# Layer-norm statistics and the normalisation tail of the conv layer: late sums accumulated in PSUM, z tiles interleaved, and the centre / scale / split order on the Vector engine rewritten

A Trainium2 kernel in Tile, reviewed for correctness before it was run.

## The reference

~~~python
import math
import jax
import jax.numpy as jnp
from jax import lax
import numpy as np
D_MODEL = 1024
BATCH = 1
SEQ = 128
DEPTH = 2
DEC_BATCH = 1
DEC_SEQ = 512
PAST_LEN = 128
GRID_W = 64
N_MIXERS = 2
N_CONV_LAYERS = (DEPTH + 1) // 2
N_SSD_LAYERS = DEPTH // 2
CONV_WIDTH = 2 * D_MODEL
CONV_K = 31
SSD_INNER = 2 * D_MODEL
SSD_HEAD_DIM = 64
SSD_HEADS = SSD_INNER // SSD_HEAD_DIM
SSD_GROUPS = 4
D_STATE = 128
SSD_CONV_K = 5
CHUNK = 128
XBC_DIM = SSD_INNER + 2 * SSD_GROUPS * D_STATE
SSD_PROJ_DIM = SSD_INNER + XBC_DIM + 2 * SSD_HEADS
EPS = 1e-6
kernel_name = 'conv_ssd_hybrid_diffusion_step'
def rms_norm(x, g):
    xf = x.astype(jnp.float32)
    y = xf * lax.rsqrt(jnp.mean(xf * xf, axis=-1, keepdims=True) + EPS)
    return (y * g.astype(jnp.float32)).astype(x.dtype)
def layer_norm(x, g, b):
    xf = x.astype(jnp.float32)
    mu = jnp.mean(xf, axis=-1, keepdims=True)
    xc = xf - mu
    var = jnp.mean(xc * xc, axis=-1, keepdims=True)
    y = xc * lax.rsqrt(var + EPS) * g.astype(jnp.float32) + b.astype(jnp.float32)
    return y.astype(x.dtype)
def depthwise_conv(x, w, b):
    k = w.shape[0]
    y = lax.conv_general_dilated(x, w[:, None, :], window_strides=(1,), padding=[(k // 2, k // 2)],
                                 dimension_numbers=('NWC', 'WIO', 'NWC'), feature_group_count=x.shape[-1])
    return y + b
def adaln_params(cond, w, b):
    m = jax.nn.silu(cond) @ w + b
    return jnp.split(m, 3, axis=-1)
def conformer_branch(h, on_grid, w_in, b_in, w_dw, b_dw, ln_g, ln_b, w_out):
    u = h @ w_in + b_in
    a, a_gate, z = jnp.split(u, 3, axis=-1)
    v = a * jax.nn.sigmoid(a_gate)
    nb, length, e = v.shape
    if on_grid:
        rows = length // GRID_W
        v = v.reshape(nb * rows, GRID_W, e)
    v = depthwise_conv(v, w_dw, b_dw).reshape(nb, length, e)
    v = jax.nn.silu(layer_norm(v, ln_g, ln_b))
    return (v * jax.nn.silu(z)) @ w_out
def ssd_scan(x, dt, a_neg, bm, cm, h0):
    f32 = jnp.float32
    b, l, nh, p = x.shape
    g, n = bm.shape[2], bm.shape[3]
    r = nh // g
    c = l // CHUNK
    xdt = (x.astype(f32) * dt[..., None]).reshape(b, c, CHUNK, g, r, p)
    la = jnp.moveaxis((dt * a_neg).reshape(b, c, CHUNK, g, r), 2, -1)
    a_cum = jnp.cumsum(la, axis=-1)
    bc = bm.astype(f32).reshape(b, c, CHUNK, g, n)
    cc = cm.astype(f32).reshape(b, c, CHUNK, g, n)
    lower = jnp.tril(jnp.ones((CHUNK, CHUNK), dtype=bool))
    seg = a_cum[..., :, None] - a_cum[..., None, :]
    decay_mat = jnp.exp(jnp.where(lower, seg, -jnp.inf))
    cb = jnp.einsum('bclgn,bcsgn->bcgls', cc, bc)
    y_diag = jnp.einsum('bcgrls,bcsgrp->bclgrp', cb[:, :, :, None] * decay_mat, xdt)
    decay_to_end = jnp.exp(a_cum[..., -1:] - a_cum)
    chunk_states = jnp.einsum('bcsgn,bcgrs,bcsgrp->bcgrpn', bc, decay_to_end, xdt)
    chunk_decay = jnp.exp(a_cum[..., -1])
    def step(state, inp):
        dec, st = inp
        return state * dec[..., None, None] + st, state
    h0g = h0.astype(f32).reshape(b, g, r, p, n)
    final, prev = lax.scan(step, h0g, (jnp.moveaxis(chunk_decay, 1, 0), jnp.moveaxis(chunk_states, 1, 0)))
    prev = jnp.moveaxis(prev, 0, 1)
    y_off = jnp.einsum('bclgn,bcgrpn,bcgrl->bclgrp', cc, prev, jnp.exp(a_cum))
    y = (y_diag + y_off).reshape(b, l, nh, p)
    return y, final.reshape(b, nh, p, n)
def ssd_branch(h, h0_f, h0_b, w_in, w_conv, b_conv, dt_bias_f, dt_bias_b, a_log_f, a_log_b, d_skip, norm_g, w_out):
    f32 = jnp.float32
    b, l, _ = h.shape
    u = h @ w_in
    z, xbc, dt_raw = jnp.split(u, [SSD_INNER, SSD_INNER + XBC_DIM], axis=-1)
    xbc = jax.nn.silu(depthwise_conv(xbc, w_conv, b_conv))
    xs, bm, cm = jnp.split(xbc, [SSD_INNER, SSD_INNER + SSD_GROUPS * D_STATE], axis=-1)
    xs = xs.reshape(b, l, SSD_HEADS, SSD_HEAD_DIM)
    bm = bm.reshape(b, l, SSD_GROUPS, D_STATE)
    cm = cm.reshape(b, l, SSD_GROUPS, D_STATE)
    dtr_f, dtr_b = jnp.split(dt_raw.astype(f32), 2, axis=-1)
    dt_f = jax.nn.softplus(dtr_f + dt_bias_f.astype(f32))
    dt_b = jax.nn.softplus(dtr_b + dt_bias_b.astype(f32))
    a_f = -jnp.exp(a_log_f.astype(f32))
    a_b = -jnp.exp(a_log_b.astype(f32))
    y_f, s_f = ssd_scan(xs, dt_f, a_f, bm, cm, h0_f)
    flip = lambda t: jnp.flip(t, axis=1)
    y_b, s_b = ssd_scan(flip(xs), flip(dt_b), a_b, flip(bm), flip(cm), h0_b)
    y = y_f + flip(y_b) + d_skip.astype(f32)[:, None] * xs.astype(f32)
    y = y.reshape(b, l, SSD_INNER) * jax.nn.silu(z.astype(f32))
    y = rms_norm(y.reshape(b, l, SSD_GROUPS, SSD_INNER // SSD_GROUPS),
                 norm_g.reshape(SSD_GROUPS, SSD_INNER // SSD_GROUPS)).reshape(b, l, SSD_INNER)
    return y.astype(h.dtype) @ w_out, s_f, s_b
def setup_inputs(seed: int = 0) -> dict:
    key = jax.random.key(seed)
    ks = jax.random.split(key, 32)
    f32 = jnp.float32
    nc, ns = N_CONV_LAYERS, N_SSD_LAYERS
    def nrm(k, shape, s):
        return jax.random.normal(k, shape, f32) * s
    def dt_bias(k):
        dt = jnp.exp(jax.random.uniform(k, (ns, SSD_HEADS), f32, math.log(1e-3), math.log(1e-1)))
        return dt + jnp.log(-jnp.expm1(-dt))
    state_shape = (DEC_BATCH, ns, SSD_HEADS, SSD_HEAD_DIM, D_STATE)
    return {
        'x_prompt': nrm(ks[0], (BATCH, SEQ, D_MODEL), 1.0),
        'x_sample': nrm(ks[1], (DEC_BATCH, DEC_SEQ, D_MODEL), 1.0),
        'state_fwd': nrm(ks[2], state_shape, 0.5),
        'state_bwd': nrm(ks[3], state_shape, 0.5),
        'c': nrm(ks[4], (DEC_BATCH, D_MODEL), 1.0),
        'c_ctx': nrm(ks[5], (D_MODEL,), 1.0),
        'ada_w': nrm(ks[6], (DEPTH, D_MODEL, 3 * D_MODEL), 0.5 * D_MODEL ** -0.5),
        'ada_b': nrm(ks[7], (DEPTH, 3 * D_MODEL), 0.02),
        'norm_g': 1.0 + nrm(ks[8], (DEPTH, D_MODEL), 0.1),
        'conv_w_in': nrm(ks[9], (nc, D_MODEL, 3 * CONV_WIDTH), D_MODEL ** -0.5),
        'conv_b_in': nrm(ks[10], (nc, 3 * CONV_WIDTH), 0.02),
        'conv_w_dw': nrm(ks[11], (nc, CONV_K, CONV_WIDTH), CONV_K ** -0.5),
        'conv_b_dw': nrm(ks[12], (nc, CONV_WIDTH), 0.02),
        'conv_ln_g': 1.0 + nrm(ks[13], (nc, CONV_WIDTH), 0.1),
        'conv_ln_b': nrm(ks[14], (nc, CONV_WIDTH), 0.02),
        'conv_w_out': nrm(ks[15], (nc, CONV_WIDTH, D_MODEL), CONV_WIDTH ** -0.5),
        'ssd_w_in': nrm(ks[16], (ns, D_MODEL, SSD_PROJ_DIM), D_MODEL ** -0.5),
        'ssd_w_conv': nrm(ks[17], (ns, SSD_CONV_K, XBC_DIM), SSD_CONV_K ** -0.5),
        'ssd_b_conv': nrm(ks[18], (ns, XBC_DIM), 0.02),
        'ssd_dt_bias_f': dt_bias(ks[19]),
        'ssd_dt_bias_b': dt_bias(ks[20]),
        'ssd_a_log_f': jnp.log(jax.random.uniform(ks[21], (ns, SSD_HEADS), f32, 1.0, 16.0)),
        'ssd_a_log_b': jnp.log(jax.random.uniform(ks[22], (ns, SSD_HEADS), f32, 1.0, 16.0)),
        'ssd_d': 1.0 + nrm(ks[23], (ns, SSD_HEADS), 0.1),
        'ssd_norm_g': 1.0 + nrm(ks[24], (ns, SSD_INNER), 0.1),
        'ssd_w_out': nrm(ks[25], (ns, SSD_INNER, D_MODEL), SSD_INNER ** -0.5),
        'final_norm_g': 1.0 + nrm(ks[26], (D_MODEL,), 0.1),
    }
def reference(x_prompt, x_sample, state_fwd, state_bwd, c, c_ctx, ada_w, ada_b, norm_g,
              conv_w_in, conv_b_in, conv_w_dw, conv_b_dw, conv_ln_g, conv_ln_b, conv_w_out,
              ssd_w_in, ssd_w_conv, ssd_b_conv, ssd_dt_bias_f, ssd_dt_bias_b, ssd_a_log_f, ssd_a_log_b,
              ssd_d, ssd_norm_g, ssd_w_out, final_norm_g):
    yp = x_prompt
    ys = x_sample
    cond_ctx = c_ctx[None, None, :]
    cond_lat = c[:, None, :]
    new_f = []
    new_b = []
    for i in range(DEPTH):
        j = i // N_MIXERS
        sh_p, sc_p, gt_p = adaln_params(cond_ctx, ada_w[i], ada_b[i])
        sh_s, sc_s, gt_s = adaln_params(cond_lat, ada_w[i], ada_b[i])
        hp = rms_norm(yp, norm_g[i]) * (1.0 + sc_p) + sh_p
        hs = rms_norm(ys, norm_g[i]) * (1.0 + sc_s) + sh_s
        if i % N_MIXERS == 0:
            cw = (conv_w_in[j], conv_b_in[j], conv_w_dw[j], conv_b_dw[j], conv_ln_g[j], conv_ln_b[j], conv_w_out[j])
            out_p = conformer_branch(hp, False, *cw)
            out_s = conformer_branch(hs, True, *cw)
        else:
            sw = (ssd_w_in[j], ssd_w_conv[j], ssd_b_conv[j], ssd_dt_bias_f[j], ssd_dt_bias_b[j],
                  ssd_a_log_f[j], ssd_a_log_b[j], ssd_d[j], ssd_norm_g[j], ssd_w_out[j])
            zero_state = jnp.zeros((yp.shape[0], SSD_HEADS, SSD_HEAD_DIM, D_STATE), jnp.float32)
            out_p, s_f, s_b = ssd_branch(hp, zero_state, zero_state, *sw)
            out_s, _, _ = ssd_branch(hs, state_fwd[:, j], state_bwd[:, j], *sw)
            new_f.append(s_f)
            new_b.append(s_b)
        yp = yp + gt_p * out_p
        ys = ys + gt_s * out_s
    y_prompt = rms_norm(yp, final_norm_g)
    y_sample = rms_norm(ys, final_norm_g)
    new_state_fwd = jnp.stack(new_f, axis=1).astype(x_prompt.dtype)
    new_state_bwd = jnp.stack(new_b, axis=1).astype(x_prompt.dtype)
    return (y_prompt, y_sample, new_state_fwd, new_state_bwd)
_drawn_inputs = setup_inputs
def setup_inputs(seed=0):
    import zlib
    import numpy as np
    out = dict(_drawn_inputs(seed))
    spreads = {}
    factors = {'conv_b_in': 8.0, 'conv_b_dw': 6.715, 'conv_ln_b': 8.0, 'ssd_d': 5.682}
    for name, (base, spread) in spreads.items():
        noise = np.random.default_rng([zlib.crc32(name.encode()), seed]).standard_normal(out[name].shape)
        drawn = base * np.exp(spread * noise) if base else spread * noise
        out[name] = jnp.asarray(drawn.astype(out[name].dtype))
    for name, factor in factors.items():
        out[name] = (out[name] * factor).astype(out[name].dtype)
    return out
~~~

## The kernel before

This version passed the check below.

Parts that the change does not touch are left out, as marked.

~~~python
from contextlib import ExitStack
import concourse.bass as bass
import concourse.tile as tile
from concourse import mybir
from concourse._compat import with_exitstack
F32 = mybir.dt.float32
F32R = mybir.dt.float32r
I32 = mybir.dt.int32
AF = mybir.ActivationFunctionType
ALU = mybir.AluOpType
P = 128
NT = 640
NP = 128
HN = 320
KD = 8
EPS = 1e-6
CK = 31
NH = 32
NG = 4
PW = 642
_C = {}
_n = 0
# ... lines 23 to 28 left out
NCST = _n
# ... lines 30 to 34 left out
def trunk(ctx: ExitStack, tc: tile.TileContext, a: dict):
    nc = tc.nc
    PSUM = bass.MemoryType.PSUM
    gp = ctx.enter_context(tc.tile_pool(name="gp", bufs=1))
    dr = ctx.enter_context(tc.tile_pool(name="dr", bufs=1, space=bass.MemoryType.DRAM))
    V, S, G, T = nc.vector, nc.scalar, nc.gpsimd, nc.tensor
    cst = gp.tile([P, NCST], F32, name="cst")
# ... lines 42 to 49 left out
    ones = gp.tile([P, P], F32, name="ones")
    V.memset(ones, 1.0)
    junk = gp.tile([P, 1], F32, name="junk1")
    epsb = gp.tile([P, 1], F32, name="epsb")
    V.memset(epsb, EPS)
    x = []
    for k in range(KD):
        x.append(gp.tile([P, NT], F32, name=f"x{k}"))
    def split_w(src, n, sub, pool=gp, bufs=(2, 3, 3)):
        wf = pool.tile([P, 1024], F32, tag="wf", bufs=bufs[0], name="wf")
        nc.sync.dma_start(out=wf[:, :n], in_=src)
        wh = pool.tile([P, 1024], F32R, tag="wh", bufs=bufs[1], name="wh")
        S.copy(out=wh[:, :n], in_=wf[:, :n])
        wl = pool.tile([P, 1024], F32R, tag="wl", bufs=bufs[2], name="wl")
# ... lines 64 to 66 left out
    ap = ap_ctx.enter_context(tc.tile_pool(name="ap", bufs=1))
    scz = ap.tile([P, KD, 32], F32, name="scz")
    V.memset(scz, 0.0)
    S.activation(out=scz[:, :, 0:2], in_=c("cond", 0, 16).rearrange("p (k c) -> p k c", c=2), func=AF.Silu)
    S.activation(out=junk, in_=scz[:, 0, 0:1], func=AF.Sqrt, scale=0.0, bias=epsb)
    mod = [gp.tile([P, 12, 2, 2], F32, name=f"mod{l}") for l in range(2)]
    def shift(l, k, cd):
# ... lines 74 to 83 left out
    def ada_products(ws, ps):
# ... lines 85 to 87 left out
        row = ap.tile([P, 256], F32, tag="ada_row", bufs=2, name="ada_row")
# ... lines 89 to 102 left out
    gsc = [gp.tile([P, KD, 2], F32, name=f"gsc{l}") for l in range(2)]
    def ada_scale(l, k):
        V.tensor_scalar(out=gsc[l][:, k, :], in0=mod[l][:, k, 1], scalar1=1.0, scalar2=c(f"ng{l}", k), op0=ALU.add, op1=ALU.mult)
    EVEN = ((0, HN, 0), (HN, NT, 0))
    ODD = ((0, 384, 0), (384, NT, 128))
    def dense(ps, wh, wl, wcol, hi, lo, first, last, banks=EVEN):
        ws, wls = wh[:, wcol : wcol + 128], wl[:, wcol : wcol + 128]
        for n, (w, h) in enumerate(((ws, hi), (wls, hi), (ws, lo))):
            for b, (t0, t1, at) in enumerate(banks):
                T.matmul(ps[:, b, at : at + t1 - t0], lhsT=w, rhs=h[:, t0:t1], start=first and n == 0, stop=last and n == 2)
    def dense_all(ps, wh, wl, tiles, wofs, banks=EVEN):
        nk = len(tiles)
        for b, (t0, t1, at) in enumerate(banks):
            for k, (hi, lo) in enumerate(tiles):
                ws, wls = wh[:, wofs[k] : wofs[k] + 128], wl[:, wofs[k] : wofs[k] + 128]
                for n, (w, t) in enumerate(((ws, hi), (ws, lo), (wls, hi))):
                    T.matmul(ps[:, b, at : at + t1 - t0], lhsT=w, rhs=t[:, t0:t1], start=k == 0 and n == 0, stop=k == nk - 1 and n == 2)
    SEGS = ((0, slice(0, 64)), (1, slice(64, HN)))
    def halves(t):
        return t.rearrange("p (b n) -> p b n", b=2)
    def gated_residual(l, m, ps):
        for cd, sl in SEGS:
            xv = halves(x[m])[:, :, sl]
            V.scalar_tensor_tensor(out=xv, in0=ps[:, :, sl], scalar=gain(l, m, cd), in1=xv, op0=ALU.mult, op1=ALU.add)
    FIVE = tuple((ch * 128, 128) for ch in range(5))
    def column_sums(ps, tiles, parts=FIVE):
# ... lines 129 to 136 left out
    QN = 160
    def quarter_sums(ps, t, first, last):
        for q in range(4):
            T.matmul(ps[q * 32 : q * 32 + 32, :], lhsT=ones[:, 0:32], rhs=t[:, q * QN : q * QN + QN], start=first, stop=last)
    def quarter_rstd(ps, n, rqt):
        r = rqt("rq")
# ... lines 143 to 145 left out
    def quarter_spread(ps, r):
        for q in range(4):
            T.matmul(ps[:, q // 2, q % 2 * QN : q % 2 * QN + QN], lhsT=eye[:, 32 * q : 32 * q + 1].broadcast_to([P, P]), rhs=r, start=True, stop=True)
        return ps[:, :, 0:HN]
    def hbuf(name, dt=F32R):
        return gp.tile([P, NT], dt, tag="hT", bufs=16, name=name)
    def modulate(l, k, t, o, sub=V, act=False):
        hi, lo = hbuf("h_hi"), hbuf("h_lo")
        for cd, sl in SEGS:
            tv = halves(t)[:, :, sl]
            ov, hv = (halves(z)[:, :, sl] if l == 0 else halves(z[:, 0:NP] if cd == 0 else z[:, NP:NT]) for z in (o, hi))
            sc, sh = gsc[l][:, k, cd : cd + 1], shift(l, k, cd)
            S.activation(out=hv, in_=tv, func=AF.Identity, scale=sc, bias=sh)
            if act:
                S.activation(out=ov, in_=tv, func=AF.Identity, scale=sc, bias=sh)
            else:
                V.tensor_scalar(out=ov, in0=tv, scalar1=sc, scalar2=sh, op0=ALU.mult, op1=ALU.add)
        sub.tensor_sub(out=lo, in0=o, in1=hi.bitcast(F32))
        return hi, lo
    def keep_order(begun):
        prev = {}
        for ins in nc.cur_bb.bb.instructions[begun:]:
            e = str(ins.engine)
            if e in prev:
                tc.add_manual_dep(ins, prev[e], mybir.DependencyInfo(mybir.DependencyClass.NoSync, mybir.DependencyReason.DATA), reason="order")
# ... lines 171 to 174 left out
    pp = pa_ctx.enter_context(tc.tile_pool(name="l0ps", bufs=1, space=PSUM))
    def mm(name):
        return pp.tile([P, 2, 512], F32, tag="mm", bufs=2, name=name)
    tm_ctx = ctx.enter_context(ExitStack())
    tmp = tm_ctx.enter_context(tc.tile_pool(name="tm", bufs=1))
    cst0.append(tmp.tile([P, NCST0], F32, name="cst0"))
    px_ctx = ExitStack()
    px = px_ctx.enter_context(tc.tile_pool(name="xps", bufs=1, space=PSUM))
    with tc.tile_pool(name="sp", bufs=1) as sp, tc.tile_pool(name="sps", bufs=1, space=PSUM) as sps:
        def stt(name):
            return sp.tile([P, NT], F32, tag="st", bufs=11, name=name)
        def wat(name):
            return sp.tile([P, 1024], F32, tag="wa", bufs=12, name=name)
        def ada(k):
            ada_block(*ada_load(0, k, wat, 4), sps.tile([P, 512], F32, tag="ada", bufs=2, name="ada"))
            ada_scale(0, k)
        def product(k, xr):
            h.append(modulate(0, k, xr[k], stt("modo"), V, k % 2 == 1))
            for (g, ps), (wh, wl) in zip(first, wfirst):
                dense(ps, wh, wl, k * 128, *h[k], k == 0, k == 7)
        for k in range(KD):
            nc.sync.dma_start(out=x[k], in_=a["x"][:, k, :])
        rps = px.tile([P, 2, 512], F32, tag="x", bufs=1, name="rps")
        with tc.high_priority(offset=1000):
            for k in range(KD):
                sq = stt("rms_sq")
                S.activation(out=sq, in_=x[k], func=AF.Square)
                quarter_sums(rps[:, 0, 320:480], sq, k == 0, k == KD - 1)
            pr0 = quarter_spread(rps, quarter_rstd(rps[:, 0, 320:480], 1024, lambda name: sp.tile([P, QN], F32, name=name)))
            rs0 = stt("rs0")
            S.copy(out=halves(rs0), in_=pr0)
        S.activation(out=junk, in_=rs0[:, 0:1], func=AF.Sigmoid)
        wfirst = []
        for k, (g, where) in enumerate(((16, {}), (0, {}), (17, dict(pool=sp, bufs=(1, 1, 1))))):
            ada(k)
            wfirst.append(split_w(a["w_in1"][g], 1024, G, **where))
        first = [(16, mm("u16_")), (0, mm("u0_")), (17, px.tile([P, 2, 512], F32, tag="x", bufs=1, name="u17_"))]
        nc.sync.dma_start(out=cst0[0], in_=a["cst"][:, NCST : NCST + NCST0])
        xr = []
        for k in range(KD):
            if k < 5:
                ada(k + 3)
            xr.append(stt("xr"))
            V.tensor_mul(out=halves(xr[k]), in0=halves(x[k]), in1=halves(rs0) if k else pr0)
            product(k, xr)
    with tc.tile_pool(name="l0", bufs=1) as lp:
        def cs(name, dt=F32):
            return lp.tile([P, NT], dt, tag="cs", bufs=32, name=name)
        ssum = lp.tile([P, 2 * QN], F32, name="ssum")
        Z_AT = {3: (0, 1), 5: (2, 3), 7: (4, 5), 9: (6, 7), 11: (8, 9), 13: (10, 11)}
        Z_END = range(12, 16)
        order = [1]
        for i in range(16):
            order += [18 + i, 2 + i] * (i < 14) + [32 + j for j in Z_AT.get(i, ())]
        order += [32 + j for j in Z_END]
        ahead = []
        def in_tile(mt):
            while len(ahead) < 2 and order:
                m = order.pop(0)
                ahead.append((m, split_w(a["w_in1"][m], 1024, G)))
            m, (wh, wl) = ahead.pop(0)
            assert m == mt
            ps = mm(f"u{mt}_")
            dense_all(ps, wh, wl, h, [k * 128 for k in range(KD)])
            return ps
        cv = [None] * 16
        eb = []
        for i in range(3):
            t = lp.tile([P, 2, 30], F32, name=f"eb{i}")
            G.memset(t, 0.0)
            eb.append(t)
        def sigmoid(i, psg):
            sg = tmp.tile([P, NT], F32, tag="tm", bufs=2, name="sg")
            S.activation(out=halves(sg), in_=psg[:, :, 0:HN], func=AF.Sigmoid, bias=c("b_in", 16 + i))
            return sg
        def gate(i, sg, psa):
            v = tmp.tile([P, NT], F32, tag="v", bufs=4, name="v")
            V.scalar_tensor_tensor(out=halves(v), in0=psa[:, :, 0:HN], scalar=c("b_in", i), in1=halves(sg), op0=ALU.add, op1=ALU.mult)
            return i, v
        def w_dw(i, tap):
            return c("w_dw", i * CK + tap)
        def rows(t):
            return t.rearrange("p (r w) -> p r w", w=64)
        def conv(items, npool, final=False):
            order = sorted((t for t in range(CK) if t != 15), key=lambda t: -abs(t - 15))
            late, taps = order[:npool], order[npool:]
            accs = [cvp.tile([P, 1024], F32, tag="cva", bufs=2, name="cva")[:, 0:NT] for _ in items]
            for (i, v), acc in zip(items, accs):
                S.activation(out=acc, in_=v, func=AF.Identity, scale=w_dw(i, 15), bias=c("b_dw", i))
                if final:
                    G.memset(cv[i], 0.0)
            for tap in taps:
                d = tap - 15
                lo, hi = max(0, -d), min(64, 64 - d)
                for (i, v), acc in zip(items, accs):
                    V.scalar_tensor_tensor(out=rows(acc)[:, :, lo:hi], in0=rows(v)[:, :, lo + d : hi + d], scalar=w_dw(i, tap), in1=rows(acc)[:, :, lo:hi], op0=ALU.mult, op1=ALU.add)
            for (i, v), acc in zip(items, accs):
                out = cv[i]
                e = eb[i % 3]
                S.copy(out=e[:, 0, 14:29], in_=v[:, HN : HN + 15])
                S.copy(out=e[:, 1, 0:15], in_=v[:, 49:64])
                oa = out[:, 49:64]
                seam = bass.AP(tensor=oa.tensor, offset=oa.offset, ap=[list(oa.ap[0]), [HN - 49, 2], [1, 15]])
                ea = e[:, :, :]
                win = bass.AP(tensor=ea.tensor, offset=ea.offset, ap=[list(ea.ap[0]), [30, 2], [1, 15], [1, 15]])
                wa = w_dw(i, 16)
                wv = bass.AP(tensor=wa.tensor, offset=wa.offset, ap=[list(wa.ap[0]), [-16, 2], [1, 15], [0, 15]])
                pr = lp.tile([P, 2, 15, 15], F32, tag="pr", bufs=1, name="seam")
                G.tensor_tensor(out=pr, in0=win, in1=wv, op=ALU.mult)
                for a0, a1, n in ((0, 8, 7), (0, 4, 4), (0, 2, 2), (0, 1, 1)):
                    G.tensor_add(out=pr[:, :, a0 : a0 + n, :], in0=pr[:, :, a0 : a0 + n, :], in1=pr[:, :, a1 : a1 + n, :])
                if final:
                    G.tensor_add(out=seam, in0=seam, in1=pr[:, :, 0, :])
                tps = []
                for tap in late:
                    d = tap - 15
                    lo, hi = max(0, -d), min(64, 64 - d)
                    tp = lp.tile([P, 10, 52], F32, tag="tp", bufs=3, name="tp")
                    S.activation(out=tp[:, :, 0 : hi - lo], in_=rows(v)[:, :, lo + d : hi + d], func=AF.Copy, scale=w_dw(i, tap))
                    tps.append((tp, lo, hi))
                if not final:
                    S.copy(out=out, in_=acc)
                for tp, lo, hi in tps:
                    G.tensor_add(out=rows(out)[:, :, lo:hi], in0=rows(out)[:, :, lo:hi], in1=tp[:, :, 0 : hi - lo])
                if final:
                    V.tensor_add(out=out, in0=out, in1=acc)
                else:
                    G.tensor_add(out=seam, in0=seam, in1=pr[:, :, 0, :])
        def ln_sums(i, ps):
            sq = tmp.tile([P, NT], F32, tag="tm", bufs=2, name="sq")
            S.activation(out=sq, in_=cv[i], func=AF.Square)
            for t, s in ((cv[i], 0), (sq, QN)):
                quarter_sums(ps[:, s : s + QN], t, True, True)
            if i:
                V.tensor_add(out=ssum, in0=ssum, in1=ps[:, 0 : 2 * QN])
            else:
                V.tensor_copy(out=ssum, in_=ps[:, 0 : 2 * QN])
        sz = [None] * 16
        def side(i):
            ps = mm("side")
            row = None
            if loaded:
                l, b, ws = loaded.pop(0)
                row = ada_products(ws, ps[:, 0, :])
            if i >= 0:
                ln_sums(i, ps[:, 1, :])
            if late:
                loaded.append(ada_load(*late.pop(0), cst_w, 2))
            return row and (l, b, row)
        def turned(sd, ps):
            if sd:
                l, b, row = sd
                ada_turn(row, ps[:, 0, HN : HN + 4])
                return lambda: ada_bias(l, b, ps[:, 0, HN : HN + 4])
            return lambda: None
        def gated(i):
            psg = in_tile(16 + i)
            sg = sigmoid(i, psg)
            sd = side(i - 6)
            psa = in_tile(i)
            bias = turned(sd, psa)
            item = gate(i, sg, psa)
            bias()
            return item
        def z_tile(j):
            ps = in_tile(32 + j)
            sz[j] = cs(f"sz{j}")
            S.activation(out=halves(sz[j]), in_=ps[:, :, 0:HN], func=AF.Silu, bias=c("b_in", 32 + j))
        def cst_w(name):
            return cs(name)
        late = [(0, 8 + b) for b in range(4)] + [(1, b) for b in range(8)]
        loaded = []
        sg0, sg1 = (sigmoid(i, first[n][1]) for i, n in ((0, 0), (1, 2)))
        px_ctx.close()
        cvp = pa_ctx.enter_context(tc.tile_pool(name="cvps", bufs=1, space=PSUM))
        items = [gate(0, sg0, first[1][1])]
        items.append(gate(1, sg1, in_tile(1)))
        for i in range(16):
            if i < 14:
                items.append(gated(i + 2))
            cv[i] = cs(f"cv{i}")
            conv([items[i]], (7, 6, 7, 6, 7, 6, 7, 6, 7, 6, 7, 6, 6, 4, 3, 3)[i], i >= 14)
            for j in Z_AT.get(i, ()):
                z_tile(j)
            if i > 13:
                for j in range(5 * i - 60, 5 * i - 55):
                    if j < 15:
                        ln_sums(j, mm("side")[:, 1, :])
        while late:
            loaded.append(ada_load(*late.pop(0), cst_w, 2))
        worder = []
        for pi, nm in ((0, 3), (1, 3), (2, 2)):
            for kp in range(8):
                worder.append((a[f"w_out1_{pi}"][kp], 2 * nm * 128))
        wahead = []
        def w_out1(depth):
            while len(wahead) < depth and worder:
                wahead.append(split_w(*worder.pop(0), G if len(worder) > 18 else V))
        def w_next():
            w_out1(2)
            return wahead.pop(0)
        pst = cvp.tile([P, 1024], F32, tag="cva", bufs=2, name="pst")
        ln_sums(15, pst[:, 0:512])
        mr = lp.tile([P, 2, QN], F32, name="mr")
        todo = []
        def then(ins):
            if todo:
                tc.add_manual_dep(ins.ins, todo[-1].ins.name, mybir.DependencyInfo(mybir.DependencyClass.NoSync, mybir.DependencyReason.DATA), reason="order")
            todo.append(ins)
        def centre(i):
            then(V.tensor_sub(out=cv[i], in0=cv[i], in1=mu))
        mq, rq = mr[:, 0], mr[:, 1]
        then(V.tensor_scalar(out=mr, in0=ssum.rearrange("p (a n) -> p a n", a=2), scalar1=1.0 / 2048, scalar2=None, op0=ALU.mult))
        msq = lp.tile([P, QN], F32, name="msq")
        then(V.tensor_mul(out=msq, in0=mq, in1=mq))
        then(V.tensor_sub(out=rq, in0=rq, in1=msq))
        then(V.tensor_scalar(out=rq, in0=rq, scalar1=0.0, scalar2=None, op0=ALU.max))
        root = S.activation(out=rq, in_=rq, func=AF.Sqrt, bias=epsb)
        then(V.reciprocal(out=rq, in_=rq))
        mu = tmp.tile([P, NT], F32, tag="tm", bufs=2, name="mu")
        rl = tmp.tile([P, NT], F32, tag="tm", bufs=2, name="rl")
        pmr = [cvp.tile([P, 1024], F32, tag="cva", bufs=2, name="pmr").rearrange("p (b n) -> p b n", b=2) for _ in range(2)]
        for q in range(4):
            T.matmul(pmr[q // 2][:, q % 2, 0 : 2 * QN], lhsT=eye[:, 32 * q : 32 * q + 1].broadcast_to([P, P]), rhs=mr.rearrange("p a n -> p (a n)"), start=True, stop=True)
        for s, t in ((0, mu), (QN, rl)):
            for b in range(2):
                S.copy(out=t[:, b * HN : b * HN + HN].rearrange("p (q n) -> p q n", q=2), in_=pmr[b][:, :, s : s + QN])
        for j in Z_END:
            z_tile(j)
        w_out1(2)
        for i in range(8):
            centre(i)
        yh, yl = [], []
        def scaled(i):
            t = cv[i]
            then(V.tensor_mul(out=t, in0=t, in1=rl))
            S.activation(out=t, in_=t, func=AF.Silu, scale=c("ln_g", i), bias=c("ln_b", i))
            G.tensor_mul(out=sz[i], in0=sz[i], in1=t)
            hi = cs("y_hi", F32R) if i < 4 else hbuf("y_hi")
            S.copy(out=hi, in_=sz[i])
            yh.append(hi)
        def low(i):
            lo = cs("y_lo", F32R)
            then(V.tensor_sub(out=lo, in0=sz[i], in1=yh[i].bitcast(F32)))
            yl.append(lo)
        for i in range(16):
            scaled(i)
            if i > 3:
                low(i - 4)
            if 1 <= i < 9:
                centre(i + 7)
        for i in range(12, 16):
            low(i)
        S.activation(out=junk, in_=yh[15][:, 0:1].bitcast(F32), func=AF.Sqrt, scale=0.0, bias=epsb)
        pa_ctx.close()
        pp = ctx.enter_context(tc.tile_pool(name="ps", bufs=1, space=PSUM))
        po1 = pa_ctx.enter_context(tc.tile_pool(name="o1ps", bufs=1, space=PSUM))
        def mm(name):
            return pp.tile([P, 2, 512], F32, tag="mm", bufs=2, name=name)
        def mo(name):
            return po1.tile([P, 2, 512], F32, tag="mo", bufs=2, name=name)
        for k in range(KD):
            ada_scale(1, k)
        sqs = []
        loaded += [ada_load(1, 8 + b, cst_w, 2) for b in range(4)]
        for pi, (m0, nm) in enumerate(((0, 3), (3, 3), (6, 2))):
            pss = [(mm if pi == 0 and j < 2 or pi and j else mo)(f"o{m0 + j}_") for j in range(nm)]
            for kp in range(8):
                wh, wl = w_next()
                for k2 in range(2):
                    k = 2 * kp + k2
                    for j in range(nm):
                        dense(pss[j], wh, wl, (k2 * nm + j) * 128, yh[k], yl[k], k == 0, k == 15)
            for j in range(nm):
                m = m0 + j
                gated_residual(0, m, pss[j])
                sq = cs("rms_sq")
                S.activation(out=sq, in_=x[m], func=AF.Square)
                if m == 0:
                    acc = sq
                elif m < 6:
                    V.tensor_add(out=acc, in0=acc, in1=sq)
                else:
                    sqs.append(sq)
        wfirst = [split_w(a["w_dt"], 1024, V), split_w(a["w_xbc"][0], 1024, V)]
        pgs = []
        def gates(n):
            for _ in range(n):
# ... lines 463 to 465 left out
                pgs[-1][1].append((l, b, ada_products(ws, pgs[-1][0][:, len(pgs[-1][1]), :])))
        rps = mm("rps")
        gates(2)
        quarter_sums(rps[:, 0, HN : HN + QN], acc, True, False)
        for n, sq in enumerate(sqs):
            quarter_sums(rps[:, 0, HN : HN + QN], sq, False, n == 1)
        gates(2)
        rs1 = quarter_spread(rps, quarter_rstd(rps[:, 0, HN : HN + QN], 1024, lambda name: lp.tile([P, QN], F32, name=name)))
        for ps, blocks in pgs:
            for n, (l, b, row) in enumerate(blocks):
                ada_turn(row, ps[:, n, 256:260])
                ada_bias(l, b, ps[:, n, 256:260])
        first = [mm("dt"), mm("xs")]
        h = []
        xr = []
# ... lines 481 to 489 left out
    lp = l1_ctx.enter_context(tc.tile_pool(name="l1", bufs=1))
    if True:
        def t2k(name):
            return lp.tile([P, 656], F32, tag="xs", bufs=3, name=name)
        def tnt(name):
            return t2k(name)[:, 0:NT]
        def in_tile(name, src):
            ps = mm(name)
            wh, wl = split_w(src, 1024, V)
            dense_all(ps, wh, wl, h, [k * 128 for k in range(KD)], ODD)
            return ps
        up = []
        for i in range(2):
            t = lp.tile([P, 646], F32, name=f"up{i}")
# ... lines 504 to 514 left out
        msk = lp.tile([P, P], I32, name="msk")
        nc.sync.dma_start(out=msk, in_=a["msk"])
        colt = [lp.tile([P, 5, P], F32, name=f"cols{n}") for n in (1, 2)]
        cols1, cols2 = ([t[:, ch, :] for ch in range(5)] for t in colt)
        decb = lp.tile([P, P, 3], F32, name="decb")
        acd = dr.tile([P, 384], F32, name="acd")
        decd = dr.tile([P, 3], F32, name="decd")
        def at(back, ch, h):
            return 64 * back + 32 * (ch // 3) + h, ch % 3 * 128
        def tr(name):
            return lp.tile([P, NT], F32, tag="yhl", bufs=8, name=name)[:, 0:384]
# ... lines 526 to 532 left out
        an = lp.tile([P, 1], F32, name="an")
        S.activation(out=an, in_=c("alog"), func=AF.Exp)
        pdt = first[0]
        for r in (0, 64):
            S.activation(out=xr[r : r + 32, :], in_=pdt[r : r + 32, 0, 0:384], func=AF.Identity, bias=c("dtb")[r : r + 32, :])
            V.tensor_scalar(out=xr[r + 32 : r + 64, 0:256], in0=pdt[r + 32 : r + 64, 1, 128:384], scalar1=c("dtb")[r + 32 : r + 64, :], scalar2=None, op0=ALU.add)
        first[1] = evacuate(first[1])
        pa_ctx.close()
        pq = ctx.enter_context(tc.tile_pool(name="l1ps", bufs=1, space=PSUM))
        V.scalar_tensor_tensor(out=e, in0=xr, scalar=-1.0, in1=xr, op0=ALU.mult, op1=ALU.min)
        S.activation(out=e, in_=e, func=AF.Exp)
        V.tensor_scalar(out=rp, in0=xr, scalar1=0.0, scalar2=None, op0=ALU.max)
        S.activation(out=v, in_=rp, func=AF.Exp, scale=-1.0)
        V.tensor_scalar(out=q, in0=e, scalar1=2.0, scalar2=None, op0=ALU.add)
        V.reciprocal(out=q, in_=q)
        V.tensor_mul(out=t, in0=e, in1=q)
        V.tensor_mul(out=t, in0=t, in1=t)
        V.tensor_scalar(out=u, in0=t, scalar1=1.0 / 17, scalar2=None, op0=ALU.mult)
        for n in (15, 13, 11, 9, 7, 5, 3):
            V.scalar_tensor_tensor(out=u, in0=u, scalar=1.0 / n, in1=t, op0=ALU.add, op1=ALU.mult)
        V.tensor_scalar(out=u, in0=u, scalar1=1.0, scalar2=2.0, op0=ALU.add, op1=ALU.mult)
        V.tensor_mul(out=q, in0=q, in1=u)
        V.tensor_mul(out=v, in0=v, in1=q)
# ... lines 556 to 558 left out
        V.tensor_add(out=e, in0=e, in1=rp)
        V.tensor_scalar(out=q, in0=e, scalar1=an, scalar2=-1.0, op0=ALU.mult, op1=ALU.mult)
        ac = rp
        V.tensor_tensor_scan(out=ac[0:64, :], data0=one[0:64, :], data1=q[0:64, :], initial=0.0, op0=ALU.mult, op1=ALU.add)
        V.tensor_tensor_scan(out=ac[64:128, ::-1], data0=one[64:128, ::-1], data1=q[64:128, ::-1], initial=0.0, op0=ALU.mult, op1=ALU.add)
        nc.sync.dma_start(out=acd, in_=ac)
        V.tensor_sub(out=chunks(t)[0:64], in0=chunks(ac)[0:64, :, 127:128].broadcast_to([64, 3, 128]), in1=chunks(ac)[0:64])
# ... lines 566 to 572 left out
        de = lp.tile([P, 3], F32, name="de")
# ... lines 574 to 577 left out
        for n, z in enumerate((v, ea, t, e)):
            pt = pq.tile([P, 512], F32, tag="b", bufs=3, name="pt")
# ... lines 580 to 585 left out
        def xbc(name, j, tag, bufs):
            u = evacuate(in_tile(name, a["w_xbc"][j])) if j else first.pop()
            acc = lp.tile([P, PW], F32, tag=tag, bufs=bufs, name=name)
            S.activation(out=acc, in_=u[:, 0:PW], func=AF.Identity, scale=c("w_c", j * 5), bias=c("b_c", j))
            for d in range(1, 5):
                V.scalar_tensor_tensor(out=acc, in0=u[:, d : d + PW], scalar=c("w_c", j * 5 + d), in1=acc, op0=ALU.mult, op1=ALU.add)
            silu[name] = S.activation(out=acc, in_=acc, func=AF.Silu)
            return acc
# ... lines 594 to 600 left out
        def to_tokens(src, dst):
            for c0, c1 in ((1, 5), (0, 1)):
                pt = pq.tile([P, 512], F32, tag="tr", bufs=1, name="ptx")
# ... lines 604 to 606 left out
        def phase_x(g):
            xt = lp.tile([P, 5, 512], F32, tag="xt", bufs=2, name="xt")
# ... lines 609 to 613 left out
        def phase_bc(g):
            B = xbc("B", 16 + g, "bc", 2)
            Bt = lp.tile([P, 5, 128], F32, tag="Bt", bufs=1, name="Bt")
            to_tokens(B, Bt)
            yield
            C = xbc("C", 20 + g, "bc", 2)
# ... lines 620 to 622 left out
        def phase_z(g):
            hold = ExitStack()
            zt = lp.tile([P, 5, 512], F32, tag="zs", bufs=1, name="zs")
            zs = grp[g]["zs"] = [zt[:, ch, :] for ch in range(5)]
            for hf in range(2):
                ws = [split_w(a["w_z"][2 * g + hf, kh], 1024, V) for kh in range(2)]
                for ch in range(5):
                    ps = mm("pz")[:, 0, :]
                    if g and ch == 0 and hf == 0:
                        hold.enter_context(tc.issue_after(last_tr[g - 1].ins))
                    for k in range(KD):
                        wh, wl = ws[k // 4]
                        o = (k % 4) * 256
                        for n, (st, mv) in enumerate(((h[k][0], wh), (h[k][0], wl), (h[k][1], wh))):
                            T.matmul(ps[:, 0:256], lhsT=st[:, ch * 128 : ch * 128 + 128], rhs=mv[:, o : o + 256], start=k == 0 and n == 0, stop=k == 7 and n == 2)
                    hold.close()
                    S.activation(out=zs[ch][:, hf * 256 : hf * 256 + 256], in_=ps[:, 0:256], func=AF.Silu)
# ... lines 640 to 642 left out
        def phase_b(g):
# ... lines 644 to 646 left out
            for st, key, c0 in ((sf, "st_f", 1), (sb, "st_b", 4)):
                st[c0] = lp.tile([P, 512], F32, tag="st", bufs=6, name=f"{key}{c0}")
                nc.sync.dma_start(out=st[c0], in_=a[key][g])
            def chunk_state(ch, back):
                xw = lp.tile([P, 512], F32, tag="xw", bufs=2, name="xw")
                G.tensor_mul(out=D8(xw), in0=D8(xt[ch]), in1=bc64(cols2[ch], 32 * back + o8))
                ps = pq.tile([P, 512], F32, tag="b", bufs=3, name="pst")
                T.matmul(ps, lhsT=Bt[:, ch, :], rhs=xw, start=True, stop=True)
                return ps
            def chain(step, back):
# ... lines 657 to 660 left out
                st[nx] = lp.tile([P, 512], F32, tag="st", bufs=6, name="stn")
# ... lines 662 to 665 left out
            def final_prompt(back):
                ps = chunk_state(0, back)
                o = lp.tile([P, 512], F32, tag="st", bufs=6, name="stp")
                S.copy(out=o, in_=ps)
                nc.sync.dma_start(out=a["o_st"][back, g], in_=o)
            ssq = lp.tile([P, 5], F32, tag="ssq", bufs=2, name="ssq")
            def chunk_y(ch, n):
                l0 = cofs(ch)
                gfs = []
                for hq in range(2):
                    gf = lp.tile([P, 4, 128], F32, tag="gf", bufs=5, name="gf")
                    gb = lp.tile([P, 4, 128], F32, tag="gf", bufs=5, name="gb")
# ... lines 678 to 688 left out
                pcb = pq.tile([P, 512], F32, tag="b", bufs=3, name="pcb")
# ... lines 690 to 692 left out
                cbd = lp.tile([P, 1], F32, tag="cbd", bufs=2, name="cbd")
                V.scalar_tensor_tensor(out=pcb[:, 128:256], in0=pcb[:, 0:128], scalar=1.0, in1=eye, op0=ALU.mult, op1=ALU.mult, accum_out=cbd)
                co = lp.tile([P, 8], F32, tag="co", bufs=2, name="co")
                V.scalar_tensor_tensor(out=co, in0=cols2[ch][:, 96 + o8 : 104 + o8], scalar=cbd, in1=c("d", o8, 8), op0=ALU.mult, op1=ALU.add)
                y = lp.tile([P, 512], F32, tag="y", bufs=2, name="y")
                G.tensor_mul(out=D8(y), in0=D8(xt[ch]), in1=co.unsqueeze(2).broadcast_to([P, 8, 64]))
                py = pq.tile([P, 512], F32, tag="b", bufs=3, name="py")
# ... lines 700 to 702 left out
                if ch:
                    for st, o in ((sf, 64 + o8), (sb, 96 + o8)):
                        po = pq.tile([P, 512], F32, tag="b", bufs=3, name="po")
                        T.matmul(po, lhsT=C[:, l0 : l0 + 128], rhs=st[ch], start=True, stop=True)
                        yo = lp.tile([P, 512], F32, tag="yo", bufs=2, name="yo")
# ... lines 708 to 711 left out
                sq = lp.tile([P, 512], F32, tag="yo", bufs=2, name="ysq")
                S.activation(out=sq, in_=zs[ch], func=AF.Square, accum_out=ssq[:, n : n + 1])
            for s in range(3):
                chain(s, 0)
# ... lines 716 to 722 left out
            for j in range(4):
                for lst in (yh, yl):
                    lst.append(lp.tile([P, NT], F32R, tag="yhl", bufs=8, name="yhl") if g < 3 else hbuf("yhl"))
            def normalised(n0, n1, pieces):
# ... lines 727 to 731 left out
                for j in range(4):
                    gj = c("sn_g", 4 * g + j)
                    for chs, view in pieces:
                        pt = pq.tile([P, 512], F32, tag="b", bufs=3, name="pty")
# ... lines 736 to 741 left out
                        S.activation(out=ho, in_=pv, func=AF.Copy, scale=gj)
                        V.scalar_tensor_tensor(out=lw, in0=pv, scalar=gj, in1=ho.bitcast(F32), op0=ALU.mult, op1=ALU.subtract)
                    yield
            order = (4, 3, 2, 1, 0) if g < 3 else (4, 3, 0, 2, 1)
            prompt = ((0,), lambda t: halves(t)[:, :, 0:64])
            for n, ch in enumerate(order):
# ... lines 748 to 750 left out
                yield
                if g == 3 and n == 2:
                    yield from normalised(0, 3, (((3, 4), lambda t: t[:, HN + 64 : NT]), prompt))
            if g < 3:
                yield from normalised(0, 5, (((1, 2, 3, 4), lambda t: halves(t)[:, :, 64:HN]), prompt))
            else:
                yield from normalised(3, 5, (((1, 2), lambda t: t[:, 64:HN]),))
        def out2(g):
            yh, yl = grp[g]["yh"], grp[g]["yl"]
            for mp in range(4):
                wh, wl = split_w(a["w_out2"][g, mp], 1024, G)
                for j in range(2):
                    ps = mm("o2")
                    dense_all(ps, wh, wl, list(zip(yh, yl)), [k * 256 + j * 128 for k in range(4)])
                    gated_residual(1, 2 * mp + j, ps)
                yield
        AHEAD = 1000
# ... lines 768 to 783 left out
        for mp in range(4):
# ... lines 785 to 789 left out
            wf = gp.tile([P, 1024], F32, tag="wf", bufs=2, name="wf")
# ... lines 791 to 798 left out
        for b in (1, 0):
            tok = slice(b * HN, b * HN + HN)
            acc = lp.tile([P, HN], F32, tag="xs", bufs=3, name="acc")
            for m in range(KD):
                ps = mm("o2")[:, 0, 0:HN]
                for k in range(4):
                    wh, wl = (z[:, m % 2 * 128 : m % 2 * 128 + 128] for z in w[k, m // 2])
                    for n, (wt, t) in enumerate(((wh, yh[k]), (wh, yl[k]), (wl, yh[k]))):
                        T.matmul(ps, lhsT=wt, rhs=t[:, tok], start=k == 0 and n == 0, stop=k == 3 and n == 2)
                for cd, sl in SEGS:
                    xv = x[m][:, tok][:, sl]
                    V.scalar_tensor_tensor(out=xv, in0=ps[:, sl], scalar=gain(1, m, cd), in1=xv, op0=ALU.mult, op1=ALU.add)
                if m == 0:
                    S.activation(out=acc, in_=x[m][:, tok], func=AF.Square)
                else:
                    sq = lp.tile([P, HN], F32, tag="xs", bufs=3, name="sq")
                    S.activation(out=sq, in_=x[m][:, tok], func=AF.Square)
                    if m < KD - 1:
                        V.tensor_add(out=acc, in0=acc, in1=sq)
            ps = pq.tile([P, 512], F32, tag="b", bufs=3, name="rps")
            column_sums(ps[:, 384:387], [acc, sq], parts)
            rc = gp.tile([P, 5], F32, tag="rc", bufs=1, name="rc")
            for p, cols in ((P, slice(0, 2)), (64, slice(2, 3))):
# ... lines 822 to 824 left out
            for k in range(KD):
                o = lp.tile([P, 512], F32, tag="st", bufs=6, name="fo")[:, 0:HN]
                V.scalar_tensor_tensor(out=o, in0=x[k][:, tok], scalar=c("fg", k), in1=rs, op0=ALU.mult, op1=ALU.mult)
                nc.sync.dma_start(out=a["o_y"][:, k, tok], in_=o)
def layout(inp):
# ... lines 830 to 833 left out
    xa = np.concatenate([f["x_prompt"].reshape(2, 64, 1024), f["x_sample"].reshape(2, 256, 1024)], axis=1)
    z["x"] = con(xa.reshape(NT, KD, P).transpose(2, 1, 0))
    blocks = [(k, 8 + k) for k in range(8)] + [(16 + 2 * k, 17 + 2 * k) for k in range(4)]
    wa = f["ada_w"].reshape(2, KD, P, 24, 128)
# ... lines 838 to 870 left out
    put("sn_g", cols(f["ssd_norm_g"][0]))
    put("dtb", rows4(np.concatenate([f["ssd_dt_bias_f"][0], f["ssd_dt_bias_b"][0]]))[:, None])
    put("alog", rows4(np.concatenate([f["ssd_a_log_f"][0], f["ssd_a_log_b"][0]]))[:, None])
    sel = np.zeros((P, 2), np.float32)
    for q in range(0, P, 32):
        sel[q, 0] = sel[q + 1, 1] = 1.0
    put("sel", sel)
    put("eye", np.eye(P, dtype=np.float32))
    put("d", np.broadcast_to(f["ssd_d"][0][None, :], (P, NH)))
    z["cst"] = cs
    z["msk"] = np.tril(np.ones((P, P), np.int32), -1)
    return z
OUTS = {"o_y": (P, KD, NT), "o_st": (2, NG, P, 512)}
def unlayout(o_y, o_st):
# ... lines 885 to 887 left out
    return (
        np.ascontiguousarray(y[:, :64]).reshape(1, NP, 1024),
        np.ascontiguousarray(y[:, 64:]).reshape(1, NT - NP, 1024),
        st[0],
        st[1],
    )
def kernel(**inputs):
# ... lines 895 to 899 left out
    for n, v in arrays.items():
        aps[n] = nc.dram_tensor(n, v.shape, mybir.dt.from_np(v.dtype), kind="ExternalInput").ap()
    for n, s in OUTS.items():
        aps[n] = nc.dram_tensor(n, s, F32, kind="ExternalOutput").ap()
# ... lines 904 to 908 left out
~~~

## The change

The last six channel tiles' layer-norm sums are accumulated directly in a two-bank PSUM tile, with one evacuation instead of six adds into `ssum`. The four remaining z tiles are spread between the statistics steps, so the Tensor engine has work while the mean and reciprocal root are computed. Small Sigmoid activations after z tiles bring that function's table back before the next gate needs it. In the normalisation loop each tile is centred just before it is scaled, and its low half is produced three tiles later, so the output matmuls can start sooner.

~~~diff
--- before.py
+++ after.py
@@ -219,9 +219,10 @@
             product(k, xr)
     with tc.tile_pool(name="l0", bufs=1) as lp:
         def cs(name, dt=F32):
             return lp.tile([P, NT], dt, tag="cs", bufs=32, name=name)
-        ssum = lp.tile([P, 2 * QN], F32, name="ssum")
+        ssum = lp.tile([P, 2, QN], F32, name="ssum")
+        LAG = 10
         Z_AT = {3: (0, 1), 5: (2, 3), 7: (4, 5), 9: (6, 7), 11: (8, 9), 13: (10, 11)}
         Z_END = range(12, 16)
         order = [1]
         for i in range(16):
@@ -305,11 +306,11 @@
             S.activation(out=sq, in_=cv[i], func=AF.Square)
             for t, s in ((cv[i], 0), (sq, QN)):
                 quarter_sums(ps[:, s : s + QN], t, True, True)
             if i:
-                V.tensor_add(out=ssum, in0=ssum, in1=ps[:, 0 : 2 * QN])
+                V.tensor_add(out=ssum, in0=ssum, in1=ps[:, 0 : 2 * QN].rearrange("p (a n) -> p a n", a=2))
             else:
-                V.tensor_copy(out=ssum, in_=ps[:, 0 : 2 * QN])
+                V.tensor_copy(out=ssum, in_=ps[:, 0 : 2 * QN].rearrange("p (a n) -> p a n", a=2))
         sz = [None] * 16
         def side(i):
             ps = mm("side")
             row = None
@@ -355,12 +356,10 @@
             cv[i] = cs(f"cv{i}")
             conv([items[i]], (7, 6, 7, 6, 7, 6, 7, 6, 7, 6, 7, 6, 6, 4, 3, 3)[i], i >= 14)
             for j in Z_AT.get(i, ()):
                 z_tile(j)
-            if i > 13:
-                for j in range(5 * i - 60, 5 * i - 55):
-                    if j < 15:
-                        ln_sums(j, mm("side")[:, 1, :])
+            if i in Z_AT and i < 13:
+                S.activation(out=junk, in_=sz[j][:, 0:1], func=AF.Sigmoid)
         while late:
             loaded.append(ada_load(*late.pop(0), cst_w, 2))
         worder = []
         for pi, nm in ((0, 3), (1, 3), (2, 2)):
@@ -372,10 +371,19 @@
                 wahead.append(split_w(*worder.pop(0), G if len(worder) > 18 else V))
         def w_next():
             w_out1(2)
             return wahead.pop(0)
-        pst = cvp.tile([P, 1024], F32, tag="cva", bufs=2, name="pst")
-        ln_sums(15, pst[:, 0:512])
+        z_tile(Z_END[0])
+        pst = cvp.tile([P, 1024], F32, tag="cva", bufs=2, name="pst").rearrange("p (a n) -> p a n", a=2)
+        for i in range(LAG, 16):
+            sq = tmp.tile([P, NT], F32, tag="tm", bufs=2, name="sq")
+            S.activation(out=sq, in_=cv[i], func=AF.Square)
+            for t, s in ((cv[i], 0), (sq, 1)):
+                quarter_sums(pst[:, s, 0:QN], t, i == LAG, i == 15)
+            if i == 14:
+                z_tile(Z_END[1])
+        V.tensor_add(out=ssum, in0=ssum, in1=pst[:, :, 0:QN])
+        z_tile(Z_END[2])
         mr = lp.tile([P, 2, QN], F32, name="mr")
         todo = []
         def then(ins):
             if todo:
@@ -383,9 +391,9 @@
             todo.append(ins)
         def centre(i):
             then(V.tensor_sub(out=cv[i], in0=cv[i], in1=mu))
         mq, rq = mr[:, 0], mr[:, 1]
-        then(V.tensor_scalar(out=mr, in0=ssum.rearrange("p (a n) -> p a n", a=2), scalar1=1.0 / 2048, scalar2=None, op0=ALU.mult))
+        then(V.tensor_scalar(out=mr, in0=ssum, scalar1=1.0 / 2048, scalar2=None, op0=ALU.mult))
         msq = lp.tile([P, QN], F32, name="msq")
         then(V.tensor_mul(out=msq, in0=mq, in1=mq))
         then(V.tensor_sub(out=rq, in0=rq, in1=msq))
         then(V.tensor_scalar(out=rq, in0=rq, scalar1=0.0, scalar2=None, op0=ALU.max))
@@ -398,13 +406,10 @@
             T.matmul(pmr[q // 2][:, q % 2, 0 : 2 * QN], lhsT=eye[:, 32 * q : 32 * q + 1].broadcast_to([P, P]), rhs=mr.rearrange("p a n -> p (a n)"), start=True, stop=True)
         for s, t in ((0, mu), (QN, rl)):
             for b in range(2):
                 S.copy(out=t[:, b * HN : b * HN + HN].rearrange("p (q n) -> p q n", q=2), in_=pmr[b][:, :, s : s + QN])
-        for j in Z_END:
-            z_tile(j)
+        z_tile(Z_END[3])
         w_out1(2)
-        for i in range(8):
-            centre(i)
         yh, yl = [], []
         def scaled(i):
             t = cv[i]
             then(V.tensor_mul(out=t, in0=t, in1=rl))
@@ -417,14 +422,13 @@
             lo = cs("y_lo", F32R)
             then(V.tensor_sub(out=lo, in0=sz[i], in1=yh[i].bitcast(F32)))
             yl.append(lo)
         for i in range(16):
+            centre(i)
             scaled(i)
-            if i > 3:
-                low(i - 4)
-            if 1 <= i < 9:
-                centre(i + 7)
-        for i in range(12, 16):
+            if i > 2:
+                low(i - 3)
+        for i in range(13, 16):
             low(i)
         S.activation(out=junk, in_=yh[15][:, 0:1].bitcast(F32), func=AF.Sqrt, scale=0.0, bias=epsb)
         pa_ctx.close()
         pp = ctx.enter_context(tc.tile_pool(name="ps", bufs=1, space=PSUM))
~~~

## The check

The check is the build for the chip, then a run in the instruction-level simulator with its race detector on. The run must end, and the outputs must be finite and agree with the reference within bounds. The ways it can end:

A. it passes
B. a data race: two accesses to the same memory (SBUF, PSUM or DRAM) that nothing orders, a PSUM bank conflict among them
C. a semaphore race: a wait that different increments can meet, or an increment or clear that is not ordered with a wait and can change what the wait sees
D. deadlock or hang: instructions wait on each other for ever, whether the build finds the cycle, the simulator stops, or the run times out
E. NaN or inf turns up in an output or on the way
F. wrong values: finite, but they differ from the reference by more than the check allows
G. a read of memory that was never written or still holds another tile's data, or an access out of bounds
H. the build refuses the kernel: no space, an operand or instruction that the hardware rules do not allow, or a check of the builder such as low-precision accumulation
I. the chip stops the program with an error

## The review, before the run

The rewritten normalisation loop carries the most risk, because it changes when `cs` slots come free relative to a forced Vector order.

**`cs` slots (tag "cs", `bufs=32`).** Sixteen `cv[i]` and sixteen `sz[j]` come from `cs(...)`. The `ada_load` tiles from `cst_w` are finished by then: `late` has 12 entries, and the 14 calls of `side` load and consume all of them. When `z_tile(Z_END[3])` has written `sz[15]`, all 32 slots are live.

The tail then asks for more. `hi = cs("y_hi", F32R) if i < 4 else hbuf("y_hi")` takes four slots, and `lo = cs("y_lo", F32R)` takes one per tile.
- `cv[i]` comes free only after `G.tensor_mul(out=sz[i], in0=sz[i], in1=t)`.
- `sz[i]` comes free only after the subtraction in `low(i)`. That instruction also writes `lo`, so `sz[i]` cannot supply its own `lo` slot.

Old order: `low(0)` followed `scaled(4)`. Five `cv` tiles were free, four went to `y_hi`, and one was left for `lo0`. From there each `low` frees an `sz`. The margin was exactly one slot.

New order: `if i > 2: low(i - 3)` puts `low(0)` after `scaled(3)`.
- Freed: `cv[0..3]`, 4 slots.
- Taken: `y_hi` 0..3, 4 slots.
- Live: `cv[4..15]` (12), `sz[0..15]` (16) and `y_hi` (4), which makes 32.
- `lo0` is the 33rd tile.

The next slot to come free is `cv[4]`, after `centre(4)`, `scaled(4)`'s multiply, the Silu and the GpSimd multiply.

Both Vector instructions pass through `then`, which calls `tc.add_manual_dep(ins.ins, todo[-1].ins.name, ...)`. Each is therefore ordered behind the previous entry. The chain reads centre3, mul3, low0, centre4, mul4. So low0 waits for a slot from `cv[4]`, and `cv[4]` waits for mul4, which must follow low0. The scheduler may not move centre4 ahead as other ready work, because the edge forbids it. This is a cycle over slots that the build should find. The `hT` tag does not help, since only `i >= 4` uses `hbuf`.

**PSUM accumulation in `pst`.** The tile is 1024 fp32, so `s` = 0 and 1 are separate banks. `quarter_sums` writes quadrant `q` with start at `i == LAG` and stop at `i == 15`. Each bank × quadrant holds one open group, which the Trainium skill's "PSUM — Partial Sum Buffer" page requires when the first matmul clears the written bits. Safe.

**Coverage of the sums.** `side(i - 6)` over `gated(2..15)` covers tiles 0..9, and the new loop covers 10..15. Each tile is summed once, and `ssum` is initialised at tile 0. Safe.

**PSUM capacity and reuse.** `mm` takes 2×2 banks and `cva` takes 2×2, for eight in all. The two `pmr` tiles depend on `mr`, hence on the add that reads `pst`, so `pst` is released before the second is needed. Safe.

**`tm` slots.** Six `sq` tiles rotate through two buffers and are freed by their matmuls. `mu` and `rl` follow. Safe.

**Weight order.** The `z_tile` calls run 12, 13, 14, 15, which matches `order` and the `assert m == mt`. `w_out1(2)` still follows the last one. Safe.

**Shapes.** `ssum` is `[P, 2, QN]`. The rearranged PSUM slices and `pst[:, :, 0:QN]` match it, and `mr` has the same shape. Safe.

**Sigmoid touch.** `sz[j]` exists after the preceding loop, and `junk` is a tracked scratch tile. Safe.

**Numerics.** Six fp32 tiles are summed in PSUM instead of SBUF, and centring still precedes scaling. The difference is negligible.

Least trusted place: `if i > 2: low(i - 3)` against `bufs=32` and the `then` chain. A lag of four, or one more `cs` buffer if SBUF allows, would break the cycle.

A 4%, B 1%, C 0.5%, D 91%, E 0.5%, F 1%, G 0.5%, H 1%, I 0.5%

Forecast: D.

## The result

The version deadlocked.

~~~text
DeadlockException: Deadlock detected!
Tile wf_4849 (needed by I-4850, InstDMACopy from kernel.py::60) is waiting for a slot of tag 'wf' (without tag= or offset=, a tile's tag is its name) of pool 'gp' (bufs=2); all of that tag's slots are held by wf_4765, wf_4807.
Tile wh_4767 (needed by I-4768, InstTensorCopy from kernel.py::62) is waiting for a slot of tag 'wh' (without tag= or offset=, a tile's tag is its name) of pool 'gp' (bufs=3); all of that tag's slots are held by wh_4497, wh_4503, wh_4725.
Tile y_lo_4531 (needed by I-4532, InstTensorTensor from kernel.py::423) is waiting for a slot of tag 'cs' of pool 'l0' (bufs=32); all of that tag's slots are held by cv10_3232, cv11_3436, cv12_3745, cv13_3926, cv14_4091, cv15_4141, cv4_1669, cv5_1873, cv6_2190, cv7_2394, cv8_2711, cv9_2915, sz0_1462, sz10_4032, sz11_4089, sz12_4246, sz13_4354, sz14_4422, sz15_4493, sz1_1519, sz2_1983, sz3_2040, sz4_2504, sz5_2561, sz6_3025, sz7_3082, sz8_3546, sz9_3603, y_hi_4511, y_hi_4517, y_hi_4523, y_hi_4529.
If the tiles on a line above must be live at the same time, raise bufs= for their tag or give some of them another tag.
  line 908, in kernel: with tile.TileContext(nc, schedule_with_timeline_sim=True) as tc:
~~~

## The repair

A later version passed the same check. Against the failing version:

~~~diff
--- before.py
+++ after.py
@@ -409,19 +409,19 @@
                 S.copy(out=t[:, b * HN : b * HN + HN].rearrange("p (q n) -> p q n", q=2), in_=pmr[b][:, :, s : s + QN])
         z_tile(Z_END[3])
         w_out1(2)
         yh, yl = [], []
         def scaled(i):
             t = cv[i]
             then(V.tensor_mul(out=t, in0=t, in1=rl))
             S.activation(out=t, in_=t, func=AF.Silu, scale=c("ln_g", i), bias=c("ln_b", i))
             G.tensor_mul(out=sz[i], in0=sz[i], in1=t)
-            hi = cs("y_hi", F32R) if i < 4 else hbuf("y_hi")
+            hi = cs("y_hi", F32R) if i < 3 else hbuf("y_hi")
             S.copy(out=hi, in_=sz[i])
             yh.append(hi)
         def low(i):
             lo = cs("y_lo", F32R)
             then(V.tensor_sub(out=lo, in0=sz[i], in1=yh[i].bitcast(F32)))
             yl.append(lo)
         for i in range(16):
             centre(i)
             scaled(i)
@@ -434,20 +434,21 @@
         pp = ctx.enter_context(tc.tile_pool(name="ps", bufs=1, space=PSUM))
         po1 = pa_ctx.enter_context(tc.tile_pool(name="o1ps", bufs=1, space=PSUM))
         def mm(name):
             return pp.tile([P, 2, 512], F32, tag="mm", bufs=2, name=name)
         def mo(name):
             return po1.tile([P, 2, 512], F32, tag="mo", bufs=2, name=name)
         for k in range(KD):
             ada_scale(1, k)
         sqs = []
-        loaded += [ada_load(1, 8 + b, cst_w, 2) for b in range(4)]
         for pi, (m0, nm) in enumerate(((0, 3), (3, 3), (6, 2))):
+            if pi != 1:
+                loaded += [ada_load(1, 8 + pi + b, cst_w, 2) for b in range(2)]
             pss = [(mm if pi == 0 and j < 2 or pi and j else mo)(f"o{m0 + j}_") for j in range(nm)]
             for kp in range(8):
                 wh, wl = w_next()
                 for k2 in range(2):
                     k = 2 * kp + k2
                     for j in range(nm):
                         dense(pss[j], wh, wl, (k2 * nm + j) * 128, yh[k], yl[k], k == 0, k == 15)
             for j in range(nm):
                 m = m0 + j
~~~

## Which parts matter

Each of these was run through the same check:

- only the part of the repair at lines 418 to 418 (from `hi = cs("y_hi", F32R) if i < 4 else hbuf("y_hi")`) of the failing version: passed the check
- only the part of the repair at lines 443 to 445 (from `loaded += [ada_load(1, 8 + b, cst_w, 2) for b in range(4)]`) of the failing version: deadlocked, as before

## Why

**The lines.** Three lines meet in the last loop.
- `if i > 2:` / `low(i - 3)` puts `low(0)` directly after `scaled(3)`. Before the change, `if i > 3:` / `low(i - 4)` put it after `scaled(4)`.
- `hi = cs("y_hi", F32R) if i < 4 else hbuf("y_hi")` takes four slots of tag `cs`.
- `then` chains every Vector instruction of the loop to the previous one.

**The count.** Tag `cs` has `bufs=32`. Once `z_tile(Z_END[3])` has run, 16 `cv` and 16 `sz` tiles fill it. Trips 0 to 3 release `cv0` to `cv3` and hand those four slots to four `y_hi` tiles. At `low(0)`, 12 + 16 + 4 = 32 slots are held.

The message lists exactly these: `cv4` to `cv15`, `sz0` to `sz15`, and four `y_hi`. No `y_lo` holds a slot, so `y_lo_4531`, written at `kernel.py::423`, is the first one, that of `low(0)`.

**The cycle.** In code order, no instruction that would free a holder comes before `low(0)`.
- `cv4` is last read by `G.tensor_mul(out=sz[i], in0=sz[i], in1=t)` in trip 4.
- `sz0` is last read by the subtraction of `low(0)` itself.
- The `y_hi` tiles are read by the output matmuls after the loop.

The multiply of `scaled(4)` sits behind `low(0)` in the `then` chain, so it cannot be moved ahead. `low(0)` waits for a slot, and the next slot waits for `low(0)`. Before the change `cv4` was already free at that point, a margin of exactly one slot.

**The other two lines of the message are consequences.**
- `wh_4497` and `wh_4503` are numbered after `sz15_4493` and before the first `y_hi`. The only splits there are the two of `w_out1(2)`.
- They are read by `dense(..., yh[k], yl[k], ...)` after the loop, which needs the missing `y_lo`.
- `wh_4767`, later in code, therefore waits for a `wh` slot.
- The pending copies into `wh` keep `wf_4765` and `wf_4807` held, so `wf_4849` waits too.

**The repair.** Changing `i < 4` to `i < 3` moves the fourth `y_hi` to the 16-slot `hT` tag. That tag then serves 13 `y_hi` tiles instead of 12. Trips 0 to 3 now free four `cs` slots and use three, so `lo0` gets the fourth. `low(0)` then releases `sz0`, and from there each trip frees slots.

This line alone passed, so it is the cure. It removes the cycle rather than hiding it, with the same one-slot margin as before.

Splitting the four `ada_load(1, 8 + b, cst_w, 2)` calls into two pairs has nothing to do with the deadlock. Alone it still deadlocked, and without it the kernel passes. Those tiles are requested after the whole loop.

The accumulation in `pst`, the moved `z_tile` calls, the Sigmoid touches and the moved `centre` calls are all intact in the passing run.

**Not settled.** Going back to a lag of four in the new loop, raising `bufs`, or dropping the `then` chain are not among the runs shown. Why the `ada_load` calls were split is not shown.

## On a chip

No program reaches a chip, because the build stops at `with tile.TileContext(...)` with `DeadlockException`, as the tool message shows. The cycle is in the kernel's own order and buffer count, not a quirk of the checker. The Trainium skill's page "Debugging Trainium Hangs" names an unsatisfiable set of dependencies as a usual cause of hangs, but no such run on a chip is shown.

## The review in hindsight

The review was right in both letter and cause. The deciding step was comparing slots freed with slots taken at `low(0)` in both versions: five freed and four taken before, four and four after. From that it concluded that "`lo0` is the 33rd tile", and its inventory of 12 `cv`, 16 `sz` and 4 `y_hi` is exactly the tool's list.

The second necessary step was to ask whether the scheduler could run trip 4 first. It quoted `tc.add_manual_dep(ins.ins, todo[-1].ins.name, ...)` and wrote out the chain to show that it could not. It had also checked that no `ada_load` tile remained in `cs`, by counting 12 entries of `late` against 14 calls of `side`.

Its remedy, "A lag of four, or one more `cs` buffer if SBUF allows, would break the cycle", follows from the same count, though neither is among the runs shown. It noted that `hT` is used only for `i >= 4`, but did not name moving that boundary as a remedy, which is what the repair did.

## What to carry to other kernels

When a change moves a producer earlier in a software-pipelined loop, recount the slots of its tag at its first trip: those held, those freed so far, and those taken. A lag may be holding a one-slot margin. Then check whether forced ordering edges place the next release behind the waiter, since such edges stop the scheduler from running the release first. If the tag is full, check whether one long-lived tile can move to another tag with spare slots, and recount both tags; here that change passed.
